# A change to a kernel

A Trainium2 kernel in raw Bass for eight cores. Each change is traced through the code before it is run; then its result is given, and at the end why.

## The inputs

From the reference program:

~~~python
D_MODEL = 1024
BATCH = 4
SEQ = 4096
DEPTH = 1
D_PLE = 256
D_MIX = 2 * D_MODEL
D_SSM = D_MIX // 2
D_CONF = D_MIX - D_SSM
SSM_HEAD_DIM = 64
SSM_HEADS = D_SSM // SSM_HEAD_DIM
SSM_GROUPS = 2
SSM_HPG = SSM_HEADS // SSM_GROUPS
SSM_STATE = 128
SSM_CONV_K = 4
CHUNK = 128
CONF_K = 31
LN_EPS = 1e-5
RMS_EPS = 1e-5
COLS = (D_SSM,
        D_SSM,
        SSM_GROUPS * SSM_STATE,
        SSM_GROUPS * SSM_STATE,
        SSM_HEADS,
        2 * D_CONF,
        D_CONF)
D_IN_PROJ = sum(COLS)
SPLITS = tuple(int(s) for s in np.cumsum(COLS)[:-1])
DEEPNORM_ALPHA = (2.0 * DEPTH) ** 0.25
DEEPNORM_BETA = (8.0 * DEPTH) ** -0.25
def setup_inputs(seed: int = 0) -> dict:
    key = jax.random.key(seed)
    ks = jax.random.split(key, 26)
    nrm = jax.random.normal
    f32 = jnp.float32
    x = nrm(ks[0], (BATCH, SEQ, D_MODEL), f32)
    p = nrm(ks[1], (DEPTH, BATCH, SEQ, D_PLE), f32)
    ln_emb_g = 1.0 + 0.02 * nrm(ks[2], (D_MODEL,), f32)
    ln_emb_b = 0.02 * nrm(ks[3], (D_MODEL,), f32)
    w_in = nrm(ks[4], (DEPTH, D_MODEL, D_IN_PROJ), f32) * D_MODEL ** -0.5
    d_xbc = D_SSM + 2 * SSM_GROUPS * SSM_STATE
    ssm_conv_w = nrm(ks[5], (DEPTH, SSM_CONV_K, d_xbc), f32) * SSM_CONV_K ** -0.5
    ssm_conv_b = 0.02 * nrm(ks[6], (DEPTH, d_xbc), f32)
    dt0 = jnp.exp(jax.random.uniform(ks[7], (DEPTH, SSM_HEADS), f32, np.log(1e-3), np.log(1e-1)))
    dt_bias = dt0 + jnp.log(-jnp.expm1(-dt0))
    a_log = jnp.log(jax.random.uniform(ks[8], (DEPTH, SSM_HEADS), f32, 1.0, 16.0))
    d_skip = 1.0 + 0.1 * nrm(ks[9], (DEPTH, SSM_HEADS), f32)
    ssm_norm_g = 1.0 + 0.02 * nrm(ks[10], (DEPTH, D_SSM), f32)
    b_glu = 0.02 * nrm(ks[11], (DEPTH, 2 * D_CONF), f32)
    conf_conv_w = nrm(ks[12], (DEPTH, CONF_K, D_CONF), f32) * CONF_K ** -0.5
    conf_conv_b = 0.02 * nrm(ks[13], (DEPTH, D_CONF), f32)
    conf_ln_g = 1.0 + 0.02 * nrm(ks[14], (DEPTH, D_CONF), f32)
    conf_ln_b = 0.02 * nrm(ks[15], (DEPTH, D_CONF), f32)
    w_out = nrm(ks[16], (DEPTH, D_MIX, D_MODEL), f32) * (DEEPNORM_BETA * (2.0 / (D_MIX + D_MODEL)) ** 0.5)
    b_out = 0.02 * nrm(ks[17], (DEPTH, D_MODEL), f32)
    ln1_g = 1.0 + 0.02 * nrm(ks[18], (DEPTH, D_MODEL), f32)
    ln1_b = 0.02 * nrm(ks[19], (DEPTH, D_MODEL), f32)
    w_ple_gate = nrm(ks[20], (DEPTH, D_MODEL, D_MODEL), f32) * D_MODEL ** -0.5
    w_ple_proj = nrm(ks[21], (DEPTH, D_PLE, D_MODEL), f32) * (DEEPNORM_BETA * (2.0 / (D_PLE + D_MODEL)) ** 0.5)
    ln2_g = 1.0 + 0.02 * nrm(ks[22], (DEPTH, D_MODEL), f32)
    ln2_b = 0.02 * nrm(ks[23], (DEPTH, D_MODEL), f32)
    return {"x": x, "p": p, "ln_emb_g": ln_emb_g, "ln_emb_b": ln_emb_b, "w_in": w_in,
            "ssm_conv_w": ssm_conv_w, "ssm_conv_b": ssm_conv_b, "dt_bias": dt_bias,
            "a_log": a_log, "d_skip": d_skip, "ssm_norm_g": ssm_norm_g, "b_glu": b_glu,
            "conf_conv_w": conf_conv_w, "conf_conv_b": conf_conv_b, "conf_ln_g": conf_ln_g,
            "conf_ln_b": conf_ln_b, "w_out": w_out, "b_out": b_out, "ln1_g": ln1_g,
            "ln1_b": ln1_b, "w_ple_gate": w_ple_gate, "w_ple_proj": w_ple_proj,
            "ln2_g": ln2_g, "ln2_b": ln2_b}
~~~

## The kernel

This version passes the check below. Parts that the changes do not touch are left out, as marked.

~~~python
import numpy as np
from contextlib import ExitStack
import concourse.bass as bass
import concourse.mybir as mybir
from concourse.bass_utils import run_bass_kernel_spmd
F32 = mybir.dt.float32
BF16 = mybir.dt.bfloat16
I32 = mybir.dt.int32
AF = mybir.ActivationFunctionType
ALU = mybir.AluOpType
D_MODEL = 1024
SEQ = 4096
# ... lines 13 to 17 left out
LN_EPS = 1e-5
# ... lines 19 to 27 left out
    def mark(self, ins):
        ins.then_inc(self.sem, 1)
        self.n += 1
    def wait(self, eng):
        if self.n > 0:
            eng.wait_ge(self.sem, self.n)
def seed_rsqrt(e, ve, y, n):
    return e.tensor_scalar(out=y[:, 0:n].bitcast(I32), in0=ve[:, 0:n].bitcast(I32), scalar1=-0.5, scalar2=MAGIC, op0=ALU.mult,
                           op1=ALU.add)
def newton(e, tk, ve, y, tb, n):
    for it in range(2):
        tk.mark(e.tensor_tensor(out=tb[:, 0:n], in0=y[:, 0:n], in1=y[:, 0:n], op=ALU.mult))
        tk.wait(e)
        tk.mark(e.tensor_tensor(out=tb[:, 0:n], in0=tb[:, 0:n], in1=ve[:, 0:n], op=ALU.mult))
        tk.wait(e)
        tk.mark(e.tensor_scalar(out=tb[:, 0:n], in0=tb[:, 0:n], scalar1=-0.5, scalar2=1.5, op0=ALU.mult, op1=ALU.add))
        tk.wait(e)
        last = e.tensor_tensor(out=y[:, 0:n], in0=y[:, 0:n], in1=tb[:, 0:n], op=ALU.mult)
        if it == 0:
            tk.mark(last)
            tk.wait(e)
    return last
def newton_stt(e, tk, ve, y, tb, n):
    for it in range(2):
        tk.mark(e.tensor_tensor(out=tb[:, 0:n], in0=y[:, 0:n], in1=y[:, 0:n], op=ALU.mult))
        tk.wait(e)
        tk.mark(e.scalar_tensor_tensor(out=tb[:, 0:n], in0=tb[:, 0:n], scalar=-0.5, in1=ve[:, 0:n], op0=ALU.mult, op1=ALU.mult))
        tk.wait(e)
        last = e.scalar_tensor_tensor(out=y[:, 0:n], in0=tb[:, 0:n], scalar=1.5, in1=y[:, 0:n], op0=ALU.add, op1=ALU.mult)
        if it == 0:
            tk.mark(last)
            tk.wait(e)
    return last
class Shared:
    pass
def newsem(nc, sems, name):
    sems.append(nc.alloc_semaphore(name=name))
# ... lines 65 to 68 left out
def sb(nc, st, name, shape, dt, side=None):
    if side is None:
        return st.enter_context(nc.sbuf_tensor(name if name.endswith("_s") else name + "_s", list(shape), dt))
    return st.enter_context(nc.sbuf_tensor(name if name.endswith("_s") else name + "_s", list(shape), dt, side=side))
def hilo_rows(e, tk, dst, f1, hf, c0, n):
    tk.mark(e.tensor_copy(out=dst[0:1, c0:c0 + n], in_=f1[0:1, 0:n]))
    tk.mark(e.tensor_copy(out=dst[32:33, c0:c0 + n], in_=f1[32:33, 0:n]))
    tk.wait(e)
    tk.mark(e.tensor_copy(out=hf[32:33, 0:n], in_=dst[32:33, c0:c0 + n]))
    tk.wait(e)
    return e.tensor_tensor(out=dst[32:33, c0:c0 + n], in0=f1[32:33, 0:n], in1=hf[32:33, 0:n], op=ALU.subtract)
def phase_ssd(nc, g):
    st = ExitStack()
# ... lines 82 to 96 left out
    xn = [sb(nc, st, f"xn{j}", [128, 2, 1024], BF16) for j in range(2)]
    bst = [sb(nc, st, f"bst{j}", [128, 2, 6], F32) for j in range(2)]
    mv = [sb(nc, st, f"mv{j}", [128, 2, 2], F32) for j in range(3)]
# ... lines 100 to 106 stand in the diff
    xdt = [sb(nc, st, f"xdt{j}", [128, 1024], BF16) for j in range(2)]
    xdd = [sb(nc, st, f"xdd{j}", [128, 1024], BF16) for j in range(2)]
    B_tm = [sb(nc, st, f"B_tm{j}", [128, 256], BF16) for j in range(2)]
    cbm = [sb(nc, st, f"cbm{j}", [128, 256], F32) for j in range(2)]
    R = [sb(nc, st, f"R{j}", [51, 2048], BF16) for j in range(2)]
# ... lines 112 to 133 left out
    uh = dead[:, 2048:2304].rearrange("p (i f t) -> p i f t", i=8, f=4)
    sgh = dead[:, 2304:2368].bitcast(F32)
    def N(name):
        return newsem(nc, sems, "A_" + name)
    const_ld, xin_ld = N("const_ld"), [N(f"xin_ld{j}") for j in range(6)]
    wx_ld, wb_ld, wc_ld, wdt_ld, wz_ld = [N(f"wx_ld{j}") for j in range(4)], N("wb_ld"), N("wc_ld"), N("wdt_ld"), N("wz_ld")
    ident, konst, dg4, dDk, rk, abc_ok, dh_ok = N("ident"), N("konst"), N("dg4"), N("dDk"), N("rk"), N("abc_ok"), N("dh_ok")
    st_ok, rs_ok, xn_ok, lnT, hT_ok, hal_cp = N("st_ok"), N("rs_ok"), N("xn_ok"), N("lnT"), N("hT_ok"), N("hal_cp")
    pj, raw_ok, conv, xc_ok, zd, gz_ok = N("pj"), N("raw_ok"), N("conv"), N("xc_ok"), N("zd"), N("gz_ok")
    dtr, v_ok, e_ok, adt_ok, cum, exi_ok, ex_ok = N("dtr"), N("v_ok"), N("e_ok"), N("adt_ok"), N("cum"), N("exi_ok"), N("ex_ok")
    dec_ok, wpre_ok, chl, chl_ok = N("dec_ok"), N("wpre_ok"), N("chl"), N("chl_ok")
    t3_ok, t3_st, L_ld, R_ld = N("t3_ok"), N("t3_st"), N("L_ld"), [N("R_ld0"), N("R_ld1")]
    xT, bT, xdt_ok, xdd_ok, btm_ok, cbm_ok = N("xT"), N("bT"), N("xdt_ok"), N("xdd_ok"), N("btm_ok"), N("cbm_ok")
    seg, lq_ok, mt_ok, yoff, yo_ev, yd, yt_ok = N("seg"), N("lq_ok"), N("mt_ok"), N("yoff"), N("yo_ev"), N("yd"), N("yt_ok")
    snew, sdec, sadd, sbf_ok = N("snew"), N("sdec"), N("sadd"), N("sbf_ok")
    ytg, ss_ok, rms_ok, yn_ok, ynT, ys_ok, ys_st = N("ytg"), N("ss_ok"), N("rms_ok"), N("yn_ok"), N("ynT"), N("ys_ok"), [N("ys_st0"), N("ys_st1")]
    yn_last = N("yn_last")
    gb, ga, hb, sg_ok, s1_ok, u_ok, u_st = N("gb"), N("ga"), N("hb"), N("sg_ok"), N("s1_ok"), N("u_ok"), [N("u_st0"), N("u_st1")]
    sgh_ok, uh_ok, uh_st = N("sgh_ok"), N("uh_ok"), N("uh_st")
    tkd, tkp, tka = Tick(N("dve_chain")), Tick(N("pool_chain")), Tick(N("act_chain"))
    NCONST = 7
    hal_at = {}
    def n0(q):
        return 10 * q if q <= 4 else 40 + 12 * (q - 4)
    T_AT = {1: 2, 3: 3, 5: 4, 7: 5, 9: 6, 11: 7, 14: 8, 17: 9, 20: 10, 23: 11, 30: 12, 33: 13, 40: 14, 43: 15}
# ... lines 159 to 163 left out
    def XC(q):
        return x_g if q == 2 else x_c[(q + 1) % 2] if q >= 3 else x_c[q]
# ... lines 166 to 173 left out
    def sp(e):
# ... lines 175 to 178 left out
        def load_R(c):
# ... lines 180 to 184 left out
            e.dma_start(out=R[c % 2][48:51, :].rearrange("r (h l) -> r h l", h=16),
# ... lines 186 to 199 left out
            e.dma_start(out=g.YS_d[:, :, mi * 128:(mi + 1) * 128], in_=ysT[c % 2][:, :, :]).then_inc(ys_st[c % 2], 16)
        def store_u(i):
            e.wait_ge(u_ok, i + 1)
# ... lines 203 to 208 stand in the diff
            load_x(i)
        load_L(4)
        load_R(16)
        load_R(17)
        for s in range(5, 9):
            for h in range(2):
# ... lines 215 to 220 left out
                if c0 >= 18:
                    store_ys(c0 - 2)
                    store_ys(c0 - 1)
# ... lines 224 to 233 stand in the diff
            e.wait_ge(ys_st[j], 16 * 8)
            e.wait_ge(u_st[j], 16 * 4)
        e.wait_ge(uh_st, 16 * 8)
    def pool(e):
        tkp.mark(e.memset(g.identf[:, :], 0.0))
        tkp.wait(e)
        tkp.mark(e.affine_select(out=g.identf[:, :], in_=g.identf[:, :], pattern=[[-1, 128]], compare_op=ALU.not_equal,
                                 fill=1.0, base=0, channel_multiplier=1))
        for j in range(4):
# ... lines 243 to 249 left out
        def ln_chain(r):
            e.wait_ge(st_ok, 2 * r + 2)
            y = g.rstd[:, 2 * r:2 * r + 2]
            m = mv[r % 3]
            tkp.mark(e.tensor_scalar_add(out=lve[:, :], in0=m[:, :, 1], scalar1=LN_EPS))
            tkp.mark(e.tensor_scalar_mul(out=lnm[:, :], in0=m[:, :, 0], scalar1=-1.0))
            tkp.wait(e)
            tkp.mark(seed_rsqrt(e, lve, y, 2))
            tkp.wait(e)
            tkp.mark(newton(e, tkp, lve, y, ltb, 2))
            tkp.wait(e)
            e.tensor_tensor(out=g.nmr[:, 2 * r:2 * r + 2], in0=lnm[:, :], in1=y, op=ALU.mult).then_inc(rs_ok, 1)
            e.wait_ge(rs_ok, r + 1)
# ... lines 263 to 302 left out
        e.tensor_scalar(out=NEGM[:, :, :], in0=U[:, :].unsqueeze(1).to_broadcast([128, 4, 128]), scalar1=30000.0, scalar2=-30000.0,
                        op0=ALU.mult, op1=ALU.add).then_inc(rk, 1)
        for j in range(2):
            tkp.mark(e.memset(R[j][:, :], 0.0))
            tkp.mark(e.memset(L[j][:, :, :], 1.0))
            for r in range(3):
                tkp.wait(e)
                ins = e.affine_select(out=R[j][:, :].rearrange("p (h l) -> p h l", h=16),
                                      in_=R[j][:, :].rearrange("p (h l) -> p h l", h=16), pattern=[[-1, 16], [0, 128]],
# ... lines 312 to 320 left out
        for s in range(5, 9):
            if s == 5:
                e.dma_start(out=g.taps[:, :, :], in_=g.c31s_d[:, :, :]).then_inc(g.tap_ld, 16)
                for t_, d_ in ((g.bga, g.bga_d), (g.bgb, g.bgb_d)):
                    e.dma_start(out=t_[:, :], in_=d_[:, :]).then_inc(g.tap_ld, 16)
                d32 = dfm32[:, :]
                tkp.mark(e.tensor_tensor(out=d32, in0=g.identf[:, 0:32], in1=g.identf[:, 32:64], op=ALU.add))
                tkp.wait(e)
                tkp.mark(e.tensor_tensor(out=d32, in0=d32, in1=g.identf[:, 64:96], op=ALU.add))
                tkp.wait(e)
                tkp.mark(e.tensor_tensor(out=d32, in0=d32, in1=g.identf[:, 96:128], op=ALU.add))
# ... lines 332 to 336 left out
            for h in range(2):
# ... lines 338 to 375 left out
                tkp.mark(e.tensor_scalar(out=rve[:, :], in0=ss[pr % 2][:, :], scalar1=1.0 / 512.0, scalar2=RMS_EPS,
                                         op0=ALU.mult, op1=ALU.add))
                tkp.wait(e)
                tkp.mark(seed_rsqrt(e, rve, y, 4))
                tkp.wait(e)
                newton(e, tkp, rve, y, rtb, 4).then_inc(rms_ok, 1)
# ... lines 382 to 393 left out
    def dve(e):
        def stats(i):
            e.wait_ge(xin_ld[i % 6], 16 * (i // 6 + 1))
            if i >= 6:
                e.wait_ge(rs_ok, i // 2 - 2)
            if i >= 2:
                e.wait_ge(st_ok, i - 1)
            for c in range(2):
                tkd.mark(e.bn_stats(out=bst[i % 2][:, c, :], in_=big[:, i % 6, c * 512:(c + 1) * 512]))
            tkd.wait(e)
            e.bn_aggr(out=mv[(i // 2) % 3][:, i % 2, :], in_=bst[i % 2][:, :, :]).then_inc(st_ok, 1)
        def hT_evac(r):
# ... lines 406 to 413 left out
            for k in range(8):
                ins = e.tensor_scalar(out=g.hT[:, q % 4, k, (r % 2) * 256:(r % 2) * 256 + 256].rearrange("p (a t) -> p a t", a=2),
                                      in0=src[:, :, k, :], scalar1=g.g0fm[:, k:k + 1], scalar2=g.b0fm[:, k:k + 1],
                                      op0=ALU.mult, op1=ALU.add)
# ... lines 418 to 439 left out
        def soft_a(src, n, c0):
            k = n // 16
            tkd.wait(e)
            tkd.mark(e.tensor_tensor(out=v3(v_[:, 0:n], k), in0=v3(src, k), in1=dtb[:, :].unsqueeze(1).to_broadcast([128, k, 16]),
                                     op=ALU.add))
# ... lines 445 to 496 left out
        def dt_b(q):
            e.wait_ge(e_ok, q - 2)
            if q >= 6:
                e.wait_ge(yd, 2 * 4 * (q - 5))
# ... lines 501 to 508 left out
        def xdt_ev(c):
            mi, q = c - 16, c // 4
            e.wait_ge(xT, c + 1)
            if mi >= 2:
                e.wait_ge(xdd_ok, min(c - 1, 31))
                e.wait_ge(yd, 2 * (mi - 1))
# ... lines 515 to 525 left out
        def mt(c, qq):
# ... lines 527 to 529 left out
            if qq == 0:
                e.wait_ge(cbm_ok, mi + 1)
                if mi >= 2:
                    e.wait_ge(yd, 2 * (mi - 1))
# ... lines 534 to 549 left out
        def yd_add(c):
            mi = c - 16
            for gg in range(2):
                e.wait_ge(yd, 2 * mi + gg + 1)
                e.wait_ge(yo_ev, 2 * mi + gg + 1)
                sl = slice(gg * 512, (gg + 1) * 512)
                e.tensor_tensor(out=yt[c % 2][:, sl], in0=yt[c % 2][:, sl], in1=g.PS[6 + gg][:, :],
                                op=ALU.add).then_inc(yt_ok, 1)
        def s_add(c):
            mi = c - 16
            e.wait_ge(sdec, mi + 1)
            for gg in range(2):
                e.wait_ge(snew, 32 + 2 * mi + gg + 1)
                sl = slice(gg * 512, (gg + 1) * 512)
                e.tensor_tensor(out=S[:, sl], in0=S[:, sl], in1=g.PS[4 + gg][:, :], op=ALU.add).then_inc(sadd, 1)
        def glu(i):
# ... lines 566 to 573 left out
            if i >= 2:
                e.wait_ge(u_st[i % 2], 16 * (i // 2))
            e.scalar_tensor_tensor(out=u_fm[i % 2], in0=g.PS[1][:, :].rearrange("p (t f) -> p f t", f=4), scalar=g.bga[:, i:i + 1],
                                   in1=sgA.rearrange("p (t f) -> p f t", f=4), op0=ALU.add, op1=ALU.mult).then_inc(u_ok, 1)
        def halo_glu(i):
            e.wait_ge(sgh_ok, i + 1)
            if i > 0:
                e.wait_ge(uh_ok, i)
# ... lines 582 to 586 left out
            e.tensor_scalar_mul(out=uh[:, i, :, :], in0=sgh.rearrange("p (t f) -> p f t", f=4),
                                scalar1=g.flag[:, 0:1]).then_inc(uh_ok, 1)
# ... lines 589 to 594 left out
        tkd.mark(e.tensor_copy(out=dhi_b[:, :], in_=dfm[:, :]))
# ... lines 596 to 600 left out
        tkd.mark(e.tensor_scalar_mul(out=abc[:, :], in0=abc[:, :], scalar1=-1.0))
# ... lines 602 to 714 left out
        tkd.mark(e.tensor_scalar(out=rve[:, :], in0=ss[1][:, :], scalar1=1.0 / 512.0, scalar2=RMS_EPS, op0=ALU.mult, op1=ALU.add))
# ... lines 716 to 718 left out
        newton_stt(e, tkd, rve, y, rtb, 4).then_inc(rms_ok, 1)
# ... lines 720 to 727 left out
    def act(e):
        def xn_ev(r):
            for i in (2 * r, 2 * r + 1):
                e.wait_ge(rs_ok, r + 1)
# ... lines 732 to 748 left out
        def silu(n):
            q, m = tile_of(n)
            e.wait_ge(conv, n + 1)
            if q >= 3:
                if q < 6:
                    e.wait_ge(bT, (4, 8, 16)[q - 3])
                else:
                    e.wait_ge(yd, 2 * 4 * (q - 5))
# ... lines 757 to 765 left out
        def btm(c):
# ... lines 767 to 769 left out
            e.activation(out=B_tm[c % 2][:, :], in_=g.psb(3)[:, 0:256], func=AF.Copy).then_inc(btm_ok, 1)
# ... lines 771 to 817 left out
        def tanh_h(i):
            e.wait_ge(hb, i + 1)
            e.activation(out=g.PS[3][:, 384:416], in_=g.PS[3][:, 384:416], func=AF.Tanh, bias=g.bgb[:, i:i + 1],
                         scale=0.5).then_inc(sgh_ok, 1)
        e.dma_start(out=c4w[:, :, :], in_=g.c4w_d[:, :, :]).then_inc(const_ld, 16)
        for t_, d_ in ((g.g0fm, g.g0fm_d), (g.b0fm, g.b0fm_d), (c4b, g.c4b_d), (abc, g.alog_d), (dtb, g.dtb_d), (dfm, g.dfm_d),
                       (g.flag, g.flag_d)):
            e.dma_start(out=t_[:, :], in_=d_[:, :]).then_inc(const_ld, 16)
# ... lines 826 to 917 left out
    def pe(e):
# ... lines 919 to 992 left out
        def chunk_T(c):
# ... lines 994 to 1005 left out
            if c == 30:
                e.wait_ge(uh_ok, 3)
# ... lines 1008 to 1044 left out
        def y_diag(c):
# ... lines 1046 to 1053 left out
            for gg in range(2):
# ... lines 1055 to 1064 left out
                ins.then_inc(yd, 1)
# ... lines 1066 to 1073 left out
        def yn_T(c):
# ... lines 1075 to 1082 left out
            for ct in range(8):
                ins = e.transpose(out=g.psb(2)[:, ct * 128:(ct + 1) * 128], in_=yn[c % 2][:, ct * 128:(ct + 1) * 128],
# ... lines 1085 to 1092 left out
        def glu(i):
# ... lines 1094 to 1102 left out
            for bank, W, sem in ((0, g.W1, gb), (1, g.W2, ga)):
                if bank == 1 and i > 0:
                    e.wait_ge(u_ok, i)
                for k in range(8):
                    ins = e.matmul(g.PS[bank][:, :], lhsT=W[:, k, i * 128:(i + 1) * 128], rhs=g.hT[:, 0, k, :], start=(k == 0), stop=(k == 7))
                ins.then_inc(sem, 1)
            if i > 0:
                e.wait_ge(uh_ok, i)
# ... lines 1111 to 1260 left out
def phase_conf(nc, g):
    st = ExitStack()
    sems = []
    Wb, Wa = g.W1, g.W2
# ... lines 1265 to 1289 stand in the diff
    def tokens(q, psi):
        return g.hT[:, q, :, :].rearrange("p k (t f) -> p k f t", f=4)[:, :, psi, :]
    def sp(e):
        def store_u(qq, i):
            P = 8 * (qq - 1) + i
            e.wait_ge(u_ok, P + 1)
# ... lines 1296 to 1316 stand in the diff
            load_u(q + 1, 1)
    def w31_part(e, blk):
        e.tensor_tensor(out=W31[:, blk, :, :, :],
# ... lines 1320 to 1329 stand in the diff
            e.tensor_tensor(out=x[:, :], in0=x[:, :], in1=CL[:, :], op=ALU.add).then_inc(nb_ok, 1)
        for q in range(4):
            if q == 3:
                e.wait_ge(gb, 24)
                e.wait_ge(ga, 24)
                for j, W in enumerate((g.W1, g.W2)):
                    e.dma_start(out=W[:, :, :].rearrange("p a b -> p (a b)").rearrange("p (k n) -> p k n", k=16),
                                in_=g.w_out[:, j * 512:(j + 1) * 512].rearrange("(k p) n -> p k n", p=128)).then_inc(g.wo_ld[j], 16)
# ... lines 1338 to 1348 stand in the diff
            e.wait_ge(sg_ok, P + 1)
            if P > 0:
                e.wait_ge(u_ok, P)
            tkd.mark(e.tensor_scalar_add(out=sg[:, :], in0=g.PS[2 * (P % 2)][:, :], scalar1=1.0))
            tkd.wait(e)
            e.wait_ge(ga, P + 1)
            if P >= 2:
                e.wait_ge(u_st[P % 2], 16 * (P // 2))
            e.scalar_tensor_tensor(out=u_fm[P % 2][:, :, :], in0=g.PS[2 * (P % 2) + 1][:, :].rearrange("p (t f) -> p f t", f=4),
                                   scalar=bga[:, i:i + 1], in1=sg[:, :].rearrange("p (t f) -> p f t", f=4), op0=ALU.add,
                                   op1=ALU.mult).then_inc(u_ok, 1)
        def conv_ev(q, gI):
            G = 8 * q + gI
            e.wait_ge(cv, G + 1)
            if q > 0 and gI == 0:
                e.wait_ge(nr_ok, 4 * q)
            e.tensor_tensor(out=cvo[:, :, gI * 128:(gI + 1) * 128].rearrange("p s (b c) -> p b s c", c=32),
# ... lines 1366 to 1383 stand in the diff
            tkd.mark(e.tensor_scalar_add(out=ve[:, :], in0=mv[:, :, 1], scalar1=LN_EPS))
# ... lines 1385 to 1391 stand in the diff
        def gam(n):
            e.wait_ge(nr_ok, n + 1)
            e.tensor_tensor(out=nn[n % 2][:, :], in0=nn[n % 2][:, :], in1=CG[:, :], op=ALU.mult).then_inc(ng_ok, 1)
# ... lines 1395 to 1398 left out
        def part(gI):
            for blk in range(4 * gI, 4 * gI + 4):
                w31_part(e, blk)
        part(0)
        for i in range(4):
            glu(1, i)
            for gI in (2 * i, 2 * i + 1):
# ... lines 1406 to 1428 stand in the diff
            e.wait_ge(gb, P + 1)
            e.activation(out=g.PS[2 * (P % 2)][:, :], in_=g.PS[2 * (P % 2)][:, :], func=AF.Tanh, bias=bgb[:, i:i + 1],
                         scale=0.5).then_inc(sg_ok, 1)
        def norm(n):
            q, psi = n // 4, n % 4
            e.wait_ge(rs_ok, q + 1)
            if n >= 2:
                e.wait_ge(y_ok, n - 1)
            e.activation(out=nn[n % 2][:, :], in_=cvo[:, 3 - psi, :], func=AF.Identity, bias=ln[:, psi:psi + 1],
                         scale=lr[:, psi:psi + 1]).then_inc(nr_ok, 1)
        def silu_g(n, h):
            e.wait_ge(gt, 2 * n + h + 1)
            if n >= 2 and h == 0:
                e.wait_ge(yT, n - 1)
            e.activation(out=gy[n % 2][:, h * 512:(h + 1) * 512], in_=g.PS[6][:, :], func=AF.Silu).then_inc(g_ok, 1)
        def silu_n(n):
            e.wait_ge(nb_ok, n + 1)
            e.activation(out=nn[n % 2][:, :], in_=nn[n % 2][:, :], func=AF.Silu).then_inc(ns_ok, 1)
        def yc_ev(n):
            q, psi = n // 4, n % 4
            e.wait_ge(yT, n + 1)
            e.activation(out=tokens(q, psi), in_=g.psb(7)[:, :].rearrange("p (a b) -> p a b", a=8), func=AF.Copy).then_inc(yc_ok, 1)
        for q in range(4):
            for i in range(4):
                if q < 3:
# ... lines 1454 to 1472 stand in the diff
            if first and P >= 2:
                e.wait_ge(u_ok, P - 1)
            for k in range(8):
                ins = e.matmul(g.PS[bank][:, :], lhsT=W[:, k, i * 128:(i + 1) * 128], rhs=g.hT[:, qq, k, :], start=(k == 0), stop=(k == 7))
            ins.then_inc(sem, 1)
        def glu_b(qq, i):
            half(qq, i, Wb, 2 * (i % 2), True, gb)
        def glu_a(qq, i):
            half(qq, i, Wa, 2 * (i % 2) + 1, False, ga)
        def conv(q, gI):
            G = 8 * q + gI
            if gI % 4 == 0:
                e.wait_ge(ut_ld[gI // 4], 64 * (q + 1))
            if G >= 2:
                e.wait_ge(cv_ok, G - 1)
            if q == 0:
                e.wait_ge(w31_d, 4 * gI + 5)
            for b in range(4):
                blk = 4 * gI + b
                o = b * 128
                for j in range(8, 0, -1):
                    e.matmul(g.PS[4 + G % 2][:, o:o + 128], lhsT=ut[:, blk, j:j + 128],
                             rhs=W31[:, blk, j - 1, :, :].rearrange("p a b -> p (a b)"), start=(j == 8), stop=False)
                ins = e.matmul(g.PS[4 + G % 2][:, o:o + 128].rearrange("p (c s) -> p c s", s=4)[:, :, 2:4], lhsT=ut[:, blk, 0:128],
                               rhs=W0[:, blk, :, :].rearrange("p a b -> p (a b)"), start=False, stop=True)
            ins.then_inc(cv, 1)
        def gate(n, h):
            q, psi = n // 4, n % 4
# ... lines 1501 to 1504 left out
            x = tokens(q, psi)
# ... lines 1506 to 1508 left out
        def y_T(n):
            e.wait_ge(y_ok, n + 1)
            if n > 0:
                e.wait_ge(yc_ok, n)
            for k in range(8):
                ins = e.transpose(out=g.psb(7)[:, k * 128:(k + 1) * 128], in_=gy[n % 2][:, k * 128:(k + 1) * 128], identity=g.identb[:, :])
            ins.then_inc(yT, 1)
# ... lines 1516 to 1546 left out
def phase_out(nc, g):
    NP = NCH // 2
    st = ExitStack()
# ... lines 1550 to 1559 left out
    h1 = [sb(nc, st, f"h1{j}", [128, 1024], F32) for j in range(6)]
    h1b = [sb(nc, st, f"h1b{j}", [128, 1024], BF16) for j in range(2)]
    h1T = [sb(nc, st, f"h1T{j}", [128, 8, 128], BF16) for j in range(2)]
# ... lines 1563 to 1569 stand in the diff
                "n": [sb(nc, st, f"{n}n{j}", [128, 2], F32) for j in range(2)]}
    l1, l2 = lnset("l1"), lnset("l2")
    f1, f2, hf = h1[0], h1[1], h1[2]
    def N(name):
        return newsem(nc, sems, "C_" + name)
    const_ld, row_ld, g0_ld, x_ld, ys_ld = N("const_ld"), N("row_ld"), N("g0_ld"), [N(f"x_ld{j}") for j in range(6)], [N("ys_ld0"), N("ys_ld1")]
    wo_ld, wg_ld, wp_ld, p_ld = g.wo_ld, [N(f"wg_ld{j}") for j in range(2)], N("wp_ld"), N("p_ld")
    kon_p, kon_d, wsc = N("kon_p"), N("kon_d"), N("wsc")
    t0_ok, g0_ok, op, r_ok = N("t0_ok"), N("g0_ok"), N("op"), N("r_ok")
    rs1, n1_ok, g1_ok, b1_ok, hb_ok, hT, h1_ok = N("rs1"), N("n1_ok"), N("g1_ok"), N("b1_ok"), N("hb_ok"), N("hT"), N("h1_ok")
    gt, pl, sg_ok, ra, rb = N("gt"), N("pl"), N("sg_ok"), N("ra"), N("rb")
    rs2, o_ok, og, ob, out_st = N("rs2"), N("o_ok"), N("og"), N("ob"), [N(f"out_st{j}") for j in range(6)]
    g1_d, b1_d, og_d, ob_d = N("g1_d"), N("b1_d"), N("og_d"), N("ob_d")
    tkd = Tick(N("dve_chain"))
    def sp(e):
        def load_x(m):
            if m >= 6:
                e.wait_ge(n1_ok, m - 5)
# ... lines 1588 to 1598 left out
        for t_, d_ in ((f1[0:33, :], g.b0row_d), (f2[0:33, :], g.boutrow_d), (ngfm[:, :], g.ngfm_d)):
            e.dma_start(out=t_, in_=d_[:, :]).then_inc(row_ld, 16)
# ... lines 1601 to 1604 left out
        for t_, d_ in ((G1, g.g1bc_d), (B1, g.b1bc_d), (G2, g.g2bc_d), (B2, g.b2bc_d)):
            e.dma_start(out=t_[:, :], in_=d_[:, :]).then_inc(const_ld, 16)
# ... lines 1607 to 1618 left out
    def pool(e):
# ... lines 1620 to 1632 left out
        def scale_out(m):
            o = h1[m % 6]
            e.wait_ge(o_ok, m + 1)
            e.tensor_tensor(out=o[:, :], in0=o[:, :], in1=G2[:, :], op=ALU.mult).then_inc(og, 1)
            e.wait_ge(og, m + 1)
            e.tensor_tensor(out=o[:, :], in0=o[:, :], in1=B2[:, :], op=ALU.add).then_inc(ob, 1)
        def affine1(m):
            x = h1[m % 6]
            e.wait_ge(n1_ok, m + 1)
            e.tensor_tensor(out=x[:, :], in0=x[:, :], in1=G1[:, :], op=ALU.mult).then_inc(g1_ok, 1)
            e.wait_ge(g1_ok, m + 1 if m < NCH - 2 else m)
            e.tensor_tensor(out=x[:, :], in0=x[:, :], in1=B1[:, :], op=ALU.add).then_inc(b1_ok, 1)
# ... lines 1645 to 1659 left out
    def dve(e):
        def stats(x, s, m):
            tkd.wait(e)
            for c in range(2):
# ... lines 1664 to 1681 stand in the diff
            e.wait_ge(g0_ok, m + 1)
            e.tensor_tensor(out=xr[m % 6][:, sl], in0=xr[m % 6][:, sl], in1=g.PS[(2 * m + nb) % 3][:, :], op=ALU.add).then_inc(r_ok, 1)
        def stats1(m):
            e.wait_ge(r_ok, 2 * m + 2)
            stats(xr[m % 6], l1, m)
        def hT_ev(m):
# ... lines 1688 to 1690 left out
            e.tensor_copy(out=h1T[m % 2][:, :, :], in_=g.psb(3)[:, :].rearrange("p (a b) -> p a b", a=8)).then_inc(h1_ok, 1)
        def r2a(m, nb):
            e.wait_ge(sg_ok, 2 * m + nb + 1)
            e.wait_ge(pl, 2 * m + nb + 1)
            e.tensor_tensor(out=g.PS[6 + nb][:, :], in0=g.PS[6 + nb][:, :], in1=sg[nb][:, :], op=ALU.mult).then_inc(ra, 1)
        def r2b(m):
            for nb in range(2):
                sl = slice(nb * 512, (nb + 1) * 512)
                e.wait_ge(ra, 2 * m + nb + 1)
                if nb == 0:
                    e.wait_ge(hb_ok, m + 1)
                e.scalar_tensor_tensor(out=h1[m % 6][:, sl], in0=h1[m % 6][:, sl], scalar=ALPHA, in1=g.PS[6 + nb][:, :], op0=ALU.mult,
                                       op1=ALU.add).then_inc(rb, 1)
            e.wait_ge(rb, 2 * m + 2)
            stats(h1[m % 6], l2, m)
        def affine(m, count, first, a, b, sem_a, sem_b):
# ... lines 1707 to 1710 left out
            e.tensor_tensor(out=x[:, :], in0=x[:, :], in1=b[:, :], op=ALU.add).then_inc(sem_b, 1)
        e.wait_ge(row_ld, 48)
        e.wait_ge(kon_p, 2)
        tkd.mark(e.scalar_tensor_tensor(out=f1[0:33, :], in0=f1[0:33, :], scalar=ALPHA, in1=f2[0:33, :], op0=ALU.mult, op1=ALU.add))
# ... lines 1715 to 1724 left out
        for t in range(NP + 1):
# ... lines 1726 to 1734 left out
                r_add(b, 0)
            if t >= 1:
                hT_ev(q)
# ... lines 1738 to 1744 stand in the diff
                r2b(p)
            if t >= 1:
# ... lines 1747 to 1753 stand in the diff
        affine(NCH - 1, o_ok, NCH, G2, B2, og_d, ob_d)
    def act(e):
        def t0(m):
# ... lines 1757 to 1760 left out
        def n1(m):
            t = m // 2
            e.wait_ge(rs1, t + 1)
# ... lines 1764 to 1767 left out
            e.activation(out=h1[m % 6][:, :], in_=xr[m % 6][:, :], func=AF.Identity, bias=l1["n"][t % 2][:, m % 2:m % 2 + 1],
                         scale=l1["r"][t % 2][:, m % 2:m % 2 + 1]).then_inc(n1_ok, 1)
# ... lines 1770 to 1779 left out
        def o(m):
            t = m // 2
            e.wait_ge(rs2, t + 1)
            e.activation(out=h1[m % 6][:, :], in_=h1[m % 6][:, :], func=AF.Identity, bias=l2["n"][t % 2][:, m % 2:m % 2 + 1],
                         scale=l2["r"][t % 2][:, m % 2:m % 2 + 1]).then_inc(o_ok, 1)
        def sig(m, nb):
            e.wait_ge(gt, 2 * m + nb + 1)
            if m > 0:
                e.wait_ge(ra, 2 * (m - 1) + nb + 1)
            e.activation(out=sg[nb][:, :], in_=g.PS[4 + nb][:, :], func=AF.Sigmoid).then_inc(sg_ok, 1)
# ... lines 1790 to 1810 left out
    def pe(e):
        def out_mm(m, nb):
            n = 2 * m + nb
            t = m // 2
            if n < 2:
                e.wait_ge(wo_ld[nb], 16)
# ... lines 1817 to 1819 left out
            for kt in range(8):
                e.matmul(bk[:, :], lhsT=g.hT[:, m // 4, kt, (m % 4) * 128:(m % 4 + 1) * 128], rhs=Wo[nb][:, 8 + kt, :], start=(kt == 0),
                         stop=False)
            if nb == 0 and m % 2 == 0:
                e.wait_ge(ys_ld[t % 2], 16 * (t // 2 + 1))
            if n < 2:
                e.wait_ge(wsc, 8 * (nb + 1))
            for kt in range(8):
                e.matmul(bk[:, :], lhsT=ys[t % 2][:, kt, (m % 2) * 128:(m % 2 + 1) * 128], rhs=Wo[nb][:, kt, :], start=False, stop=False)
            if n == 0:
                e.wait_ge(kon_d, 1)
                e.wait_ge(kon_p, 1)
            e.matmul(bk[:, :], lhsT=g.ones33[:, :], rhs=B0rows[:, nb * 512:(nb + 1) * 512], start=False, stop=True).then_inc(op, 1)
        def h_T(m):
# ... lines 1834 to 1839 stand in the diff
        def gate(m, nb):
            if m == 0:
                e.wait_ge(wg_ld[nb], 16)
            if nb == 0:
                e.wait_ge(h1_ok, m + 1)
            if m > 0:
                e.wait_ge(sg_ok, 2 * (m - 1) + nb + 1)
            for k in range(8):
                ins = e.matmul(g.PS[4 + nb][:, :], lhsT=h1T[m % 2][:, k, :], rhs=Wg[nb][:, k, :], start=(k == 0), stop=(k == 7))
            ins.then_inc(gt, 1)
        def ple(m, nb):
            if m == 0:
                e.wait_ge(wp_ld, 16)
# ... lines 1853 to 1858 stand in the diff
            ins.then_inc(pl, 1)
        for t in range(NP + 1):
# ... lines 1861 to 1884 left out
def build():
    nc = bass.Bass("TRN2", target_bir_lowering=False)
    g = Shared()
    def din(name, shape):
        return nc.dram_tensor(name, list(shape), F32, kind="ExternalInput").ap()
# ... lines 1890 to 1904 left out
    g.cbbc_d, g.cgbc_d, g.clbc_d = din("cbbc", [128, 1024]), din("cgbc", [128, 1024]), din("clbc", [128, 1024])
# ... lines 1906 to 1910 left out
    g.U_d = nc.dram_tensor("U_dram", [4, 1024, 520], BF16, kind="Internal").ap()
    with ExitStack() as st:
        g.st = st
        g.PSt = st.enter_context(nc.psum_tensor("bank", [128, 8, 512], F32))
        g.PS = [g.PSt[:, i, :] for i in range(8)]
        def psb(i):
            return g.PSt[:, i, :].bitcast(BF16)
        g.psb = psb
        R = "right"
        g.identf = sb(nc, st, "identf", [128, 128], F32, R)
        g.identb = sb(nc, st, "identb", [128, 128], BF16, R)
        g.ones33 = sb(nc, st, "ones33", [33, 128], BF16, R)
        g.flag = sb(nc, st, "flag_s", [128, 1], F32, R)
        g.g0fm = sb(nc, st, "g0fm_s", [128, 8], F32, R)
        g.b0fm = sb(nc, st, "b0fm_s", [128, 8], F32, R)
        g.rstd = sb(nc, st, "rstd", [128, 32], F32, R)
        g.nmr = sb(nc, st, "nmr", [128, 32], F32, R)
        g.hTh = sb(nc, st, "hTh", [128, 8, 32], BF16, R)
# ... lines 1929 to 1934 stand in the diff
        g.tap_ld, g.d32_ok = nc.alloc_semaphore(name="tap_ld"), nc.alloc_semaphore(name="d32_ok")
        g.wb_ld = [nc.alloc_semaphore(name=f"wglub_ld{j}") for j in range(2)]
        g.wa_ld = [nc.alloc_semaphore(name=f"wglua_ld{j}") for j in range(2)]
        g.wo_ld = [nc.alloc_semaphore(name=f"wo_ld{j}") for j in range(2)]
# ... lines 1939 to 2009 left out
~~~

## The check

Each version is built for the chip and then run in the instruction-level simulator with its race detector on. The run must end, and the outputs must be finite and agree with the reference within bounds. A version can fail by a data race, a semaphore race, a deadlock, NaN or inf, wrong values, a read of memory that it has not written, or a refusal by the build. The simulator fills memory that was never written with NaN and refuses most reads of bytes that still belong to an earlier tile.

## Change 1, to the kernel above

~~~diff
--- before.py
+++ after.py
@@ -100,7 +100,7 @@
     lve, ltb, lnm = (sb(nc, st, "lve", [128, 2], F32), sb(nc, st, "ltb", [128, 2], F32), sb(nc, st, "lnm", [128, 2], F32))
     raw = [sb(nc, st, f"raw{j}", [128, 515], BF16) for j in range(3)]
     hal = [sb(nc, st, f"hal{j}", [128, 12, 3], BF16) for j in range(2)]
-    x_c = [sb(nc, st, f"x_c{j}", [128, 12, 512], BF16) for j in range(2)]
+    x_c = [sb(nc, st, "x_c0", [128, 12, 512], BF16), g.xq]
     gzb = sb(nc, st, "gz", [128, 6, 1024], BF16)
     gz = [gzb[:, j, :] for j in range(6)]
     x_g = gzb[:, :, :].rearrange("p a b -> p (a b)").rearrange("p (m t) -> p m t", m=12)
@@ -203,6 +203,14 @@
             e.dma_start(out=g.U_d[:, i * 128:(i + 1) * 128, 8:136].rearrange("f c t -> c f t"), in_=u_fm[i % 2]).then_inc(u_st[i % 2], 16)
             e.wait_ge(uh_ok, i + 1)
             e.dma_start(out=g.U_d[:, i * 128:(i + 1) * 128, 0:8].rearrange("f c t -> c f t"), in_=uh[:, i, :, :]).then_inc(uh_st, 16)
+        def load_u(h):
+            e.wait_ge(yd, 24)
+            for j in range(2):
+                e.wait_ge(u_st[j], 32 * (h + 1))
+            e.wait_ge(uh_st, 64 * (h + 1))
+            for f in range(4):
+                e.dma_start(out=g.ut[f * 32:(f + 1) * 32, 16 * h:16 * h + 16, :],
+                            in_=g.U_d[f, h * 512:(h + 1) * 512, 0:136].rearrange("(b c) t -> c b t", c=32)).then_inc(g.ut_ld[h], 16)
         for i in range(4):
             load_x(i)
         for i in range(4, 32):
@@ -224,10 +232,13 @@
                 if s == 8:
                     for i in range(3 * h + 1, 5 * h + 3):
                         store_u(i)
+                        if i == 4:
+                            load_u(0)
                 if h == 1 and s < 8:
                     load_L(s)
                     load_R(c0 + 2)
                     load_R(c0 + 3)
+        load_u(1)
         store_ys(30)
         store_ys(31)
         for j in range(2):
@@ -1265,25 +1276,25 @@
     Wcg = sb(nc, st, "Wcg", [128, 8, 1024], BF16)
     W31 = sb(nc, st, "W31", [128, 32, 8, 32, 4], BF16)
     W0 = sb(nc, st, "W0", [128, 32, 32, 2], BF16)
-    ut = sb(nc, st, "ut", [128, 32, 136], BF16)
+    ut = g.ut
     cvo = sb(nc, st, "cvo", [128, 4, 1024], F32)
     nn = [sb(nc, st, f"nn{j}", [128, 1024], F32) for j in range(2)]
     u_fm = [sb(nc, st, f"u_fm{j}", [128, 4, 128], BF16) for j in range(2)]
-    sg = sb(nc, st, "sg", [128, 512], F32)
+    sg = g.xq[:, :, :].rearrange("p a b -> p (a b)")[:, 4352:5376].bitcast(F32)
     gy = [sb(nc, st, f"gy{j}", [128, 1024], BF16) for j in range(2)]
     CB, CG, CL = (sb(nc, st, n, [128, 1024], F32) for n in ("CB", "CG", "CL"))
     bga, bgb = g.bga, g.bgb
-    bst = [sb(nc, st, f"bstB{j}", [128, 2, 6], F32) for j in range(2)]
+    bst = [sb(nc, st, f"bstB{j}", [128, 2, 6], F32) for j in range(4)]
     mv = sb(nc, st, "mvB", [128, 4, 2], F32)
     ve, tb = sb(nc, st, "veB", [128, 4], F32), sb(nc, st, "tbB", [128, 4], F32)
     lr, ln = sb(nc, st, "lrB", [128, 4], F32), sb(nc, st, "lnB", [128, 4], F32)
     def N(name):
         return newsem(nc, sems, "B_" + name)
-    bc_ld = N("bc_ld")
+    cb_ld, bc_ld = N("cb_ld"), N("bc_ld")
     wg_ld = [N(f"wg_ld{j}") for j in range(2)]
     w31_d = N("w31_d")
     gb, ga, sg_ok, u_ok, u_st = N("gb"), N("ga"), N("sg_ok"), N("u_ok"), [N("u_st0"), N("u_st1")]
-    ut_ld, cv, cv_ok, rs_ok, nr_ok = [N("ut_ld0"), N("ut_ld1")], N("cv"), N("cv_ok"), N("rs_ok"), N("nr_ok")
+    ut_ld, cv, cv_ok, rs_ok, nr_ok = g.ut_ld, N("cv"), N("cv_ok"), N("rs_ok"), N("nr_ok")
     ng_ok, nb_ok, ns_ok, y_ok, yT, yc_ok = N("ng_ok"), N("nb_ok"), N("ns_ok"), N("y_ok"), N("yT"), N("yc_ok")
     gt, g_ok = N("gt"), N("g_ok")
     tkd, tkp, tka = Tick(N("dve_chain")), Tick(N("pool_chain")), Tick(N("act_chain"))
@@ -1296,21 +1307,20 @@
             e.dma_start(out=g.U_d[:, i * 128:(i + 1) * 128, 8 + 128 * qq:136 + 128 * qq].rearrange("f c t -> c f t"),
                         in_=u_fm[P % 2][:, :, :]).then_inc(u_st[P % 2], 16)
         def load_u(qq, h):
-            if qq > 0:
-                for j in range(2):
-                    e.wait_ge(u_st[j], 16 * (4 * (qq - 1) + 2 * h + 2))
-                e.wait_ge(cv, 8 * (qq - 1) + 4 * h + 4)
+            for j in range(2):
+                e.wait_ge(u_st[j], 16 * (4 * (qq - 1) + 2 * h + 2))
+            e.wait_ge(cv, 8 * (qq - 1) + 4 * h + 4)
             for f in range(4):
                 e.dma_start(out=ut[f * 32:(f + 1) * 32, 16 * h:16 * h + 16, :],
                             in_=g.U_d[f, h * 512:(h + 1) * 512, 128 * qq:128 * qq + 136].rearrange("(b c) t -> c b t", c=32)
                             ).then_inc(ut_ld[h], 16)
-        load_u(0, 0)
-        load_u(0, 1)
-        for t_, d_ in ((CB, g.cbbc_d), (CG, g.cgbc_d), (CL, g.clbc_d)):
-            e.dma_start(out=t_[:, :], in_=d_[:, :]).then_inc(bc_ld, 16)
+        e.dma_start(out=CB[:, :], in_=g.cbbc_d[:, :]).then_inc(cb_ld, 16)
         for q in range(3):
             for i in range(4):
                 store_u(q + 1, i)
+                if q == 0 and i == 0:
+                    for t_, d_ in ((CG, g.cgbc_d), (CL, g.clbc_d)):
+                        e.dma_start(out=t_[:, :], in_=d_[:, :]).then_inc(bc_ld, 16)
             load_u(q + 1, 0)
             for i in range(4, 8):
                 store_u(q + 1, i)
@@ -1320,10 +1330,11 @@
                         in0=g.taps[:, blk, 4:36].rearrange("p (j s) -> p j s", s=4).unsqueeze(2).to_broadcast([128, 8, 32, 4]),
                         in1=g.d32x[:, :, :].unsqueeze(1).to_broadcast([128, 8, 32, 4]), op=ALU.mult).then_inc(w31_d, 1)
     def pool(e):
+        e.wait_ge(cv, 1)
         for j in range(2):
             e.dma_start(out=Wcg[:, :, j * 512:(j + 1) * 512],
                         in_=g.w_in[:, 4624 + j * 512:5136 + j * 512].rearrange("(k p) n -> p k n", p=128)).then_inc(wg_ld[j], 16)
-        e.wait_ge(bc_ld, 48)
+        e.wait_ge(bc_ld, 32)
         def beta(n):
             x = nn[n % 2]
             e.wait_ge(ng_ok, n + 1)
@@ -1338,11 +1349,11 @@
             beta(4 * q)
             for psi in range(4):
                 n = 4 * q + psi
-                if psi < 3:
-                    beta(n + 1)
                 e.wait_ge(ns_ok, n + 1)
                 e.wait_ge(g_ok, 2 * n + 2)
                 e.tensor_tensor(out=gy[n % 2][:, :], in0=gy[n % 2][:, :], in1=nn[n % 2][:, :], op=ALU.mult).then_inc(y_ok, 1)
+                if psi < 3:
+                    beta(n + 1)
     def dve(e):
         def glu(qq, i):
             P = 8 * (qq - 1) + i
@@ -1366,18 +1377,21 @@
                             in0=g.PS[4 + G % 2][:, :].rearrange("p (b c s) -> p b s c", b=4, s=4),
                             in1=CB[:, gI * 128:(gI + 1) * 128].rearrange("p (b c) -> p b c", c=32).unsqueeze(2).to_broadcast([128, 4, 4, 32]),
                             op=ALU.add).then_inc(cv_ok, 1)
-        def stats(q):
-            e.wait_ge(cv_ok, 8 * (q + 1))
+        def half_stats(q, psi, c):
+            e.wait_ge(cv_ok, 8 * q + 4 * c + 4)
             if q > 0:
                 e.wait_ge(rs_ok, q)
+            tkd.mark(e.bn_stats(out=bst[psi][:, c, :], in_=cvo[:, 3 - psi, c * 512:(c + 1) * 512]))
+        def conv_stats(q, gI):
+            conv_ev(q, gI)
+            if gI >= 4:
+                half_stats(q, gI - 4, 0)
+        def stats(q):
             for psi in range(4):
-                sp_ = 3 - psi
-                if psi >= 2:
-                    tkd.wait(e)
-                for c in range(2):
-                    tkd.mark(e.bn_stats(out=bst[psi % 2][:, c, :], in_=cvo[:, sp_, c * 512:(c + 1) * 512]))
-                tkd.wait(e)
-                tkd.mark(e.bn_aggr(out=mv[:, psi, :], in_=bst[psi % 2][:, :, :]))
+                half_stats(q, psi, 1)
+            tkd.wait(e)
+            for psi in range(4):
+                tkd.mark(e.bn_aggr(out=mv[:, psi, :], in_=bst[psi][:, :, :]))
             tkd.wait(e)
             if q > 0:
                 e.wait_ge(nr_ok, 4 * q)
@@ -1385,7 +1399,7 @@
             tkd.wait(e)
             tkd.mark(seed_rsqrt(e, ve, lr, 4))
             tkd.wait(e)
-            tkd.mark(newton(e, tkd, ve, lr, tb, 4))
+            tkd.mark(newton_stt(e, tkd, ve, lr, tb, 4))
             tkd.wait(e)
             e.scalar_tensor_tensor(out=ln[:, :], in0=mv[:, :, 0], scalar=-1.0, in1=lr[:, :], op0=ALU.mult,
                                    op1=ALU.mult).then_inc(rs_ok, 1)
@@ -1406,23 +1420,28 @@
                 if gI < 7:
                     part(gI + 1)
                 if gI == 0:
-                    e.wait_ge(bc_ld, 48)
-                conv_ev(0, gI)
+                    e.wait_ge(cb_ld, 16)
+                conv_stats(0, gI)
         for q in range(4):
             if q > 0:
                 for i in range(4):
-                    conv_ev(q, 2 * i)
+                    conv_stats(q, 2 * i)
                     if q < 3:
                         glu(q + 1, i)
-                    conv_ev(q, 2 * i + 1)
+                    conv_stats(q, 2 * i + 1)
             stats(q)
-            gam(4 * q)
             for i in range(4):
                 n = 4 * q + i
                 if q < 3:
                     glu(q + 1, 4 + i)
-                if i < 3:
-                    gam(n + 1)
+                if n == 0:
+                    e.wait_ge(bc_ld, 32)
+                gam(n)
+                if q == 3 and i > 0:
+                    e.wait_ge(yT, n)
+                    e.tensor_copy(out=tokens(q, i - 1), in_=g.psb(7)[:, :].rearrange("p (a b) -> p a b", a=8)).then_inc(yc_ok, 1)
+        e.wait_ge(yT, 16)
+        e.tensor_copy(out=tokens(3, 3), in_=g.psb(7)[:, :].rearrange("p (a b) -> p a b", a=8)).then_inc(yc_ok, 1)
     def act(e):
         def sig_b(qq, i):
             P = 8 * (qq - 1) + i
@@ -1454,19 +1473,18 @@
                     sig_b(q + 1, i)
                 if q > 0 and i == 0:
                     yc_ev(4 * q - 1)
-            norm(4 * q)
             for i in range(4):
                 n = 4 * q + i
                 if q < 3:
                     sig_b(q + 1, 4 + i)
                 silu_g(n, 0)
-                silu_n(n)
+                if i > 0:
+                    silu_n(n - 1)
                 silu_g(n, 1)
-                if i < 3:
-                    norm(n + 1)
-                if i > 0:
+                norm(n)
+                if i > 0 and q < 3:
                     yc_ev(n - 1)
-        yc_ev(15)
+            silu_n(4 * q + 3)
     def pe(e):
         def half(qq, i, W, bank, first, sem):
             P = 8 * (qq - 1) + i
@@ -1563,7 +1581,7 @@
     sg = [sb(nc, st, f"sgC{j}", [128, 512], F32) for j in range(2)]
     bst = [sb(nc, st, f"bstC{j}", [128, 2, 6], F32) for j in range(2)]
     def lnset(n):
-        return {"mv": [sb(nc, st, f"{n}mv{j}", [128, 2, 2], F32) for j in range(2)], "ve": sb(nc, st, n + "ve", [128, 2], F32),
+        return {"mv": [sb(nc, st, f"{n}mv{j}", [128, 2, 2], F32) for j in range(2)],
                 "tb": sb(nc, st, n + "tb", [128, 2], F32),
                 "nm": sb(nc, st, n + "nm", [128, 2], F32),
                 "r": [sb(nc, st, f"{n}r{j}", [128, 2], F32) for j in range(2)],
@@ -1664,18 +1682,28 @@
                 tkd.mark(e.bn_stats(out=bst[m % 2][:, c, :], in_=x[:, c * 512:(c + 1) * 512]))
             tkd.wait(e)
             tkd.mark(e.bn_aggr(out=s["mv"][(m // 2) % 2][:, m % 2, :], in_=bst[m % 2][:, :, :]))
-        def chain(s, t, normed, done):
-            y, n, mv = s["r"][t % 2], s["n"][t % 2], s["mv"][t % 2]
+        def chain(s, t, normed, done, bank):
+            y, n, mv = s["r"][t % 2][:, :], s["n"][t % 2], s["mv"][t % 2]
+            ve, yp = (g.PS[bank][:, 2 * j:2 * j + 2] for j in range(2))
+            tb = s["tb"][:, :]
             if t >= 2:
                 e.wait_ge(normed, 2 * (t - 1))
             tkd.wait(e)
-            tkd.mark(e.tensor_scalar_add(out=s["ve"][:, :], in0=mv[:, :, 1], scalar1=LN_EPS))
-            tkd.wait(e)
-            tkd.mark(seed_rsqrt(e, s["ve"], y, 2))
-            tkd.wait(e)
-            tkd.mark(newton_stt(e, tkd, s["ve"], y, s["tb"], 2))
-            tkd.wait(e)
-            e.scalar_tensor_tensor(out=n[:, :], in0=mv[:, :, 0], scalar=-1.0, in1=y[:, :], op0=ALU.mult, op1=ALU.mult).then_inc(done, 1)
+            tkd.mark(e.tensor_scalar_add(out=ve, in0=mv[:, :, 1], scalar1=LN_EPS))
+            tkd.wait(e)
+            tkd.mark(seed_rsqrt(e, ve, y, 2))
+            for it in range(2):
+                tkd.wait(e)
+                tkd.mark(e.tensor_copy(out=yp, in_=y))
+                tkd.wait(e)
+                tkd.mark(e.tensor_tensor(out=tb, in0=y, in1=yp, op=ALU.mult))
+                tkd.wait(e)
+                tkd.mark(e.scalar_tensor_tensor(out=tb, in0=tb, scalar=-0.5, in1=ve, op0=ALU.mult, op1=ALU.mult))
+                tkd.wait(e)
+                tkd.mark(e.scalar_tensor_tensor(out=y if it == 0 else yp, in0=tb, scalar=1.5, in1=yp, op0=ALU.add, op1=ALU.mult))
+            tkd.wait(e)
+            tkd.mark(e.tensor_copy(out=y, in_=yp))
+            e.scalar_tensor_tensor(out=n[:, :], in0=mv[:, :, 0], scalar=-1.0, in1=yp, op0=ALU.mult, op1=ALU.mult).then_inc(done, 1)
         def r_add(m, nb):
             sl = slice(nb * 512, (nb + 1) * 512)
             e.wait_ge(op, 2 * m + nb + 1)
@@ -1738,7 +1766,7 @@
             if t < NP:
                 r_add(b, 1)
                 stats1(b)
-                chain(l1, t, n1_ok, rs1)
+                chain(l1, t, n1_ok, rs1, 3)
             if t >= 1:
                 r2a(p, 0)
                 r2a(p, 1)
@@ -1747,7 +1775,7 @@
                 r2a(q, 0)
                 r2a(q, 1)
                 r2b(q)
-                chain(l2, t - 1, o_ok, rs2)
+                chain(l2, t - 1, o_ok, rs2, 7)
             if t == NP - 1:
                 e.wait_ge(const_ld, 64)
                 affine(a, n1_ok, a + 1, G1, B1, g1_d, b1_d)
@@ -1834,6 +1862,8 @@
             e.wait_ge(hb_ok, m + 1)
             if m > 0:
                 e.wait_ge(h1_ok, m)
+            if m % 2 == 0:
+                e.wait_ge(rs1, m // 2 + 1)
             for k in range(8):
                 ins = e.transpose(out=g.psb(3)[:, k * 128:(k + 1) * 128], in_=h1b[m % 2][:, k * 128:(k + 1) * 128], identity=g.identb[:, :])
             ins.then_inc(hT, 1)
@@ -1853,6 +1883,8 @@
                 e.wait_ge(p_ld, 16)
             else:
                 e.wait_ge(rb, 2 * (m - 1) + nb + 1)
+                if nb == 1 and m % 2 == 0:
+                    e.wait_ge(rs2, m // 2)
             for k in range(2):
                 ins = e.matmul(g.PS[6 + nb][:, :], lhsT=pT[:, k, m * 128:(m + 1) * 128], rhs=Wp[:, k, nb * 512:(nb + 1) * 512],
                                start=(k == 0), stop=(k == 1))
@@ -1929,6 +1961,9 @@
         g.hT = sb(nc, st, "hT", [128, 4, 8, 512], BF16, R)
         g.W1 = sb(nc, st, "W1", [128, 8, 1024], BF16, R)
         g.W2 = sb(nc, st, "W2", [128, 8, 1024], BF16, R)
+        g.xq = sb(nc, st, "xq", [128, 12, 512], BF16, R)
+        g.ut = g.xq[:, :, :].rearrange("p a b -> p (a b)")[:, 0:4352].rearrange("p (b t) -> p b t", b=32)
+        g.ut_ld = [nc.alloc_semaphore(name=f"ut_ld{j}") for j in range(2)]
         g.taps = sb(nc, st, "taps", [128, 32, 36], BF16, R)
         g.d32x = sb(nc, st, "d32x", [128, 32, 4], BF16, R)
         g.bga, g.bgb = sb(nc, st, "bga", [128, 8], F32, R), sb(nc, st, "bgb", [128, 8], F32, R)
~~~

### Trace

1. The diff, in order.
- Phase A `x_c[1]` becomes `g.xq`, allocated on the right side.
- Phase A sp gains `load_u(h)`: waits on `yd`, `u_st[j]` and `uh_st`, then four DMAs from `U_d` into `g.ut`, raising `g.ut_ld[h]`. It is called after `store_u(4)` and after the loop.
- Phase B: `ut`, `sg` and `ut_ld` become shared objects; `bst` has four tiles; `cb_ld` is split from `bc_ld`; the q=0 loads go; CG and CL load after `store_u(1, 0)`.
- Phase B pool: the Wcg load waits for `cv` 1, `bc_ld` is 32, and `beta(n+1)` follows the product.
- Phase B dve: half statistics, `newton_stt`, a new `gam` order, and the last four bank-7 copies.
- Phase B act: `norm` and `silu_n` move, and `yc_ev` is limited to q < 3 inside the loop.
- Phase C: `ve` and `yp` sit in PSUM banks 3 and 7; `h_T` waits on `rs1`, and `ple` on `rs2`.
- Build: `xq`, `ut` as columns 0:4352, `ut_ld`.

2. `x_c[1]`. `XC(q)` uses it at q=1, 4 and 6, so its last tenant is q=6, chunks 24 to 27. `load_u` has `e.wait_ge(yd, 24)`: two increments for each of twelve chunks, through c=27. The printed guard in `silu`, `yd >= 2 * 4 * (q - 5)`, gives the same 24 for a hypothetical q=8. The DMA write therefore follows those PE reads. Where `dead` lies is in left-out lines; nothing can be claimed about it.

3. Does `load_u(0)` wait for the right main stores? Calls on `u_st[0]` are i=0, 2, 4, and on `u_st[1]` i=1, 3. At the call, store 4 has already been issued, so `u_st[0]` can reach 48 while the wait asks 32. Could store 4's increments fill in for store 2? DVE `glu(4)` has `e.wait_ge(u_st[i % 2], 16 * (i // 2))`, which is 32, before it raises `u_ok` to 5, and `store_u(4)` waits `u_ok` 5 before issuing. Stores 0 and 2 had therefore landed before store 4 existed. On `u_st[1]` only 1 and 3 are issued, total 32. Both waits are exact.

4. The same question for `uh_st`. Each `store_u(i)` ends with `e.wait_ge(uh_ok, i + 1)` and a DMA of `uh[:, i, :, :]` raising `uh_st` by 16. The call stands after `if i == 4`, so halo stores 0 to 4 are issued, five DMAs, up to 80 increments. `load_u(0)` waits `uh_st >= 64 * (0 + 1)`, four DMAs' worth. Does anything retire stores 0 to 3 before store 4 goes out? `halo_glu(i)` waits `sgh_ok` and `uh_ok`, not `uh_st`; it writes `uh[:, i]`, a fresh slice each time, so it has no need of `uh_st`. The sp wait on `uh_ok` concerns DVE, not DMA. The only other printed wait on `uh_st` is the final `16 * 8`. Nothing printed orders store 4 after store 3's completion.

5. Does the shared sp queue close it? The Trainium skill's DMA page says completion is not FIFO per issuing engine, and that with two DMAs in flight on one semaphore a lower multiple can be met by early increments of the later one. With 16 from each of stores 0 to 2 (48), 8 from store 3 and 8 from store 4 the count is 64. The load then reads `U_d[f, 0:512, 0:8]`, whose channels 384 to 511 belong to store 3. So the wait can be met by different increments, and the read of store 3's halo is unordered. This stands open. The second call, `load_u(1)`, asks 128 after all eight halo stores and 64 on each `u_st`, both full totals, and closes.

6. Phase B loads. Phase A gives each `ut_ld[h]` 64, matching `64 * (q + 1)` at q=0; later calls start at qq=1 and keep their `cv` and `u_st` waits. `sg` uses columns 4352:5376, 1024 bf16 or 512 fp32, beyond `ut` and inside 6144.

7. Statistics. `half_stats(q, psi, 0)` runs at gI=4..7 and waits `cv_ok` 8q+4, columns 0:512. The second half waits 8q+8. Four `bst` tiles prevent reuse inside q, and `rs_ok >= q` protects reuse across q. `tkd.wait` precedes `bn_aggr`.

8. Act and Pool order. For n=1: act does `silu_g(1,0)`, `silu_n(0)`, `silu_g(1,1)`, `norm(1)`. `silu_n(0)` needs beta(0), gam(0), norm(0), all earlier. Pool product 0 follows, then beta(1) after gam(1). `norm(n)` waits `y_ok` n-1, so its `nn` slot is free. The PE order of `y_T` against gates is left out; `yc_ev(n-1)` after `silu_g(n,1)` is consistent with no cycle.

9. Bank 7 hand-over. Act makes copies 0 to 11, counting the q=3 opening `yc_ev(11)`; DVE makes 12 to 15. `y_T(n)` waits `yc_ok` n, so the counts chain through PE, and the change of incrementer stays ordered.

10. Phase C. Bank 3 holds scratch between `hT_ev` and the next even `h_T`, which now waits `rs1` m//2+1. For bank 7, `ple(m,1)` with even m waits `rs2` m//2, after the previous chain. Each DVE instruction has at most one PSUM tensor input and writes fp32 words; `tkd.wait` separates each dependent step. The final copy to `y` precedes the increment of `done` on DVE's FIFO. The permanent 12288-byte `xq` raises phase C's residency; its total cannot be formed from printed lines.

11. Weighing. The only open fault is `uh_st >= 64` with 80 increments outstanding, in phase A, ahead of everything in phases B and C. It is structural, present on every schedule as an ambiguous wait, with the stale halo read as its possible consequence. The forecast is a semaphore race reported on that wait; an unordered `U_d` read is the next likeliest form.

Verdict before the run: it fails with a semaphore race (chance of passing: 14 in 100).

### Result

The version failed with a semaphore race.

~~~text
SemaphoreRace: SP (I-243) waits for semaphore $196 A_uh_st >= 64, which can be met by SP (I-231) (incremented it to 64) and also by SP (I-239) (incremented it to 80): on hardware the wait may pass after either.
~~~

## Trying a fix

Steps 4 and 5 found this fault. In the message, SP (I-231) is the halo store of `store_u(3)`, which brings `A_uh_st` to 64, and SP (I-239) is that of `store_u(4)`, which brings it to 80. A repair must count all five halo stores issued before `load_u(0)`, and eight before `load_u(1)`.

~~~diff
--- before.py
+++ after.py
@@ -208,5 +208,5 @@
             for j in range(2):
                 e.wait_ge(u_st[j], 32 * (h + 1))
-            e.wait_ge(uh_st, 64 * (h + 1))
+            e.wait_ge(uh_st, 16 * (3 * h + 5))
             for f in range(4):
                 e.dma_start(out=g.ut[f * 32:(f + 1) * 32, 16 * h:16 * h + 16, :],
~~~

The wait becomes 80 for `load_u(0)` and 128 for `load_u(1)`, each the full total issued so far, so no subset of increments can meet it. Store 5 is issued after the first wait. Both counts are reachable, and `store_u(4)` needs nothing from the load, so no deadlock arises. The `u_st` waits precede this one and were not reported. The main risk is a fault hidden later, in the phase B and C reordering or in the place of `dead`. Chance of passing: 77 in 100.

The patched version passed the check.

The run confirms that 80 and 128, the totals issued at the two calls, clear the race and that nothing else fails the check; the patched version was not run on a chip. The patch cures the fault. It orders slightly more than the read needs: `load_u(0)` now also waits for store 4's halo, which it does not read. "must count all five" is too strong: calling `load_u(0)` before `store_u(4)` would leave 64 as the full total. Naming stores 3 and 4 rests partly on left-out calls.

## Why change 1 failed

A wait below the total issued is exact only if it cannot be met by different increments, for instance because something orders the extra DMA after the completion of the earlier ones; here nothing did. That rests on the message and on the Trainium skill's DMA page, as step 5 has it. Before the change, `e.wait_ge(uh_st, 16 * 8)` at the end of phase A asked the full total, and the loads of `U_d` came only in phase B.

A chip could be harmed, by that page's account: the load could read halo columns of `U_d` before store 3 lands (not run).

The trace in hindsight. The forecast before the run of change 1 was right. Steps 4 and 5 decided it, and the sum 48 + 8 + 8 = 64 recounts.

Step 4 says more than the print shows in two places: the calls of `store_u` for 0 and 3, and five lines of `halo_glu` after its two waits, are left out. The message's counts bear out the five stores, so the finding is unaffected.

Step 11's "present on every schedule as an ambiguous wait" fits the message. Steps 2 and 8 leaned in part on left-out lines and said so. The patched version differs from the failing one in the single threshold and keeps the rest of the change, so the doubts about `dead`, the PE order of `y_T` and phase C's space did not fail the check.

To carry over. When a DMA wait is moved ahead of the last DMA that raises its semaphore, count the DMAs already issued at that point: a threshold below that total is safe only if it cannot be met by different increments, for instance because something orders the extra DMA after the earlier ones have landed, as `u_st[i % 2]` did through `glu`.
